# A change to a kernel

A Trainium2 kernel in raw Bass. Each change is traced through the code before it is run; then its result is given, and at the end why.

## The inputs

From the reference program:

~~~python
D_MODEL = 1024
BATCH = 1
SEQ = 256
DEPTH = 2
CTX_LEN = 256
GRID_W = 64
EPS = 1e-6
BR_WIDTH = D_MODEL // 2
N_BRANCH = 3
DA_SUB = 64
DA_VDIM = 2 * DA_SUB
DA_HEADS = BR_WIDTH // DA_VDIM
DA_QK = DA_HEADS * 2 * DA_SUB
BLOCK_Q = 128
ROPE_BASE = 10000.0
ROPE_NF = DA_SUB // 4
HY_WIDTH = BR_WIDTH
HY_SHORT = 3
HY_BANDS = 16
HY_EMB = 1 + 2 * HY_BANDS
HY_HIDDEN = 64
HY_TARGET = 1e-2
HY_FAST_DECAY = 0.3
HY_SLOW_DECAY = 1.5
HY_MIN_DECAY = math.log(HY_TARGET) / HY_SLOW_DECAY
HY_MAX_DECAY = math.log(HY_TARGET) / HY_FAST_DECAY
GM_WIDTH = BR_WIDTH
GM_GROUPS = 8
GM_CHUNK = 128
COL_K = 0
COL_V = COL_K + DA_QK
COL_Q = COL_V + BR_WIDTH
COL_GA = COL_Q + DA_QK
COL_HY = COL_GA + BR_WIDTH
COL_GB = COL_HY + 3 * HY_WIDTH
COL_GM = COL_GB + BR_WIDTH
COL_GC = COL_GM + 2 * GM_WIDTH
COL_MG = COL_GC + BR_WIDTH
COL_END = COL_MG + N_BRANCH * D_MODEL
DEPTH_2 = 1
HEAD_DIM = 64
ROPE_DIM = HEAD_DIM // 4
ROPE_THETA = 500000.0
NORM_EPS = 1e-6
ATTN_SCALE = HEAD_DIM ** -0.5
def setup_inputs(seed=0):
    out = dict(first_inputs(seed))
    for name, value in second_inputs(seed + 1).items():
        if name != "x":
            out[name + "_2"] = value
    return out
def setup_inputs(seed=0):
    import zlib
    import numpy as np
    out = dict(_drawn_inputs(seed))
    spreads = {}
    factors = {'ada_b': 2.77,
     'da_lambda': 6.628,
     'da_subln': 5.5,
     'hy_short_b': 3.892,
     'gm_ln_g': 8.0,
     'gm_ln_b': 8.0,
     'gm_bs': 3.044,
     'nsa_q_gain_2': 6.534,
     'nsa_kc_gain_2': 8.0,
     'nsa_ks_gain_2': 8.0,
     'nsa_kw_gain_2': 8.0,
     'nsa_pe_k_2': 8.0,
     'nsa_pe_v_2': 3.997,
     'moba_q_gain_2': 6.482,
     'moba_k_gain_2': 7.4,
     'g_ple_2': 3.849}
    for name, (base, spread) in spreads.items():
        noise = np.random.default_rng([zlib.crc32(name.encode()), seed]).standard_normal(out[name].shape)
        drawn = base * np.exp(spread * noise) if base else spread * noise
        out[name] = __import__('jax').numpy.asarray(drawn.astype(out[name].dtype))
    for name, factor in factors.items():
        out[name] = (out[name] * factor).astype(out[name].dtype)
    return out
~~~

## The kernel

This version passes the check below. Parts that the changes do not touch are left out, as marked.

~~~python
import math
import numpy as np
import concourse.bass as bass
from concourse import mybir
F32 = mybir.dt.float32
F32R = mybir.dt.float32r
I32 = mybir.dt.int32
ACT = mybir.ActivationFunctionType
ALU = mybir.AluOpType
AXX = mybir.AxisListType.X
P = 128
D = 1024
KT = D // P
TOK = 256
ALL = 2 * TOK
BR = 512
BT = BR // P
HEADS = 4
DEPTH = 2
EPS = 1e-6
# ... lines 21 to 26 stand in the diff
D_FF = 2816
FT = D_FF // P
NCMP = 15
# ... lines 30 to 33 left out
CONST_A = [("pick", P, 2), ("ident", P, P), ("mean_all", P, P), ("eps", P, 1), ("zero", P, 1), ("ones", P, 1), ("mean_col", P, 31),
# ... lines 35 to 41 left out
def pi_parts():
    parts, rest = [], TWO_PI
    for _ in range(3):
        scale = 2.0 ** (8 - math.ceil(math.log2(rest)))
# ... lines 46 to 56 left out
        self.t, self.kind, self.l, self.j, self.n, self.use = t, kind, l, j, n, use
def plan():
    tiles, extra, uses = [], {}, 0
    def add(kind, l, j, n, banks):
        nonlocal uses
        tiles.append(Tile(len(tiles), kind, l, j, n, uses))
        uses += banks
# ... lines 64 to 135 left out
    for pair in range(4):
        for br in range(2):
            add("up", 2, (pair, br), TOK, 2)
    for o in range(KT):
        add("wout2", 2, o, TOK, 1)
    for f in range(FT):
        add("ffg", 2, f, TOK, 0)
# ... lines 143 to 159 stand in the diff
        self.first = {}
        for T in self.tiles:
            self.first.setdefault((T.kind, T.l), T.t)
# ... lines 163 to 168 stand in the diff
            assert key not in self.table, key
            self.table[key] = (sem, self.count[sem])
            return None, 1
        assert self.table[key] == (sem, self.count[sem]), key
        return self.sems[sem], 1
    def at(self, *key):
        if self.dry:
            return None, 0
        sem, value = self.table[key]
        return self.sems[sem], value
    def landing(self, name):
        if self.dry:
            assert name not in self.table
            self.table[name] = 16
            return None, 16
        return self.sems["in_" + name], 16
# ... lines 185 to 188 left out
    def also(self, *key):
        if self.dry:
            self.table[key] = list(self.table.values())[-1]
# ... lines 192 to 199 left out
    def memory(self):
        nc, sb = self.nc, self.sb
        self.G = [nc.alloc_psum_tensor(f"gemm_bank{i}", [P, 512], F32) for i in range(4)]
        self.M = [nc.alloc_psum_tensor(f"misc_bank{i}", [P, 512], F32) for i in range(4)]
# ... lines 204 to 207 left out
        self.hhi = sb("hhi", [P, KT, ALL], F32R)
        self.hlo = sb("hlo", [P, KT, ALL], F32R)
        at = nc.sbuf_base
        self.arena = sb("arena", [P, 24, ALL])
        self.arena_r = nc.alloc_sbuf_tensor_at("arena_r", [P, 24, ALL], F32R, offset=at)
        at = nc.sbuf_base
        self.y = sb("y", [P, 12, ALL])
        self.y_r = nc.alloc_sbuf_tensor_at("y_r", [P, 12, ALL], F32R, offset=at)
        self.tmp = sb("tmp", [P, 5, ALL])
# ... lines 217 to 287 left out
        self.ah = self.arena_r[:, 0:11, :].rearrange("p a (b t) -> p (a b) t", t=TOK)
        self.al = self.arena_r[:, 11:22, :].rearrange("p a (b t) -> p (a b) t", t=TOK)
        self.ph, self.pl = self.arena_r[:, 22, :], self.arena_r[:, 23, :]
        self.out_banks = self.G + self.M
    def three(self, out, w_hi, w_lo, r_hi, r_lo, first, last):
        mm = self.pe.matmul
        mm(out, w_lo, r_hi, start=first, stop=False)
        mm(out, w_hi, r_lo, start=False, stop=False)
        return mm(out, w_hi, r_hi, start=False, stop=last)
    def pe_bank(self, use):
        if use >= 4:
# ... lines 299 to 309 stand in the diff
            self.pe_tile(self.tiles[self.pe_next])
            self.pe_next += 1
    def pe_tile(self, T):
        pe, s = self.pe, T.t % SPLIT
        hi, lo = self.whi[:, s, :], self.wlo[:, s, :]
        lead = T.t == self.first[T.kind, T.l]
        kind, j = T.kind, T.j
# ... lines 317 to 320 left out
        if kind == "ada":
# ... lines 322 to 326 left out
            for kk in range(2):
                c = 32 * ((2 * q + kk) % 4)
# ... lines 329 to 334 stand in the diff
            if j == 0:
                for i in range(ntt):
                    self.pe_bank(T.use + i)
            for kk in range(2):
                k, c = 2 * j + kk, slice(kk * 512, kk * 512 + width)
                for i in range(ntt):
                    tk = slice(i * P, (i + 1) * P)
                    m = self.three(self.G[(T.use + i) % 4][:, 0:width], self.hhi[:, k, tk], self.hlo[:, k, tk], hi[:, c], lo[:, c], k == 0, k == KT - 1)
        elif kind == "term":
# ... lines 344 to 362 left out
        elif kind == "up":
            pair, br = j
            for o in range(2):
                b = self.pe_bank(T.use + o)
                for k in range(BT):
# ... lines 368 to 370 left out
                    m = self.three(b[:, 0:TOK], hi[:, c], lo[:, c], self.hhi[:, br * BT + k, TOK:ALL], self.hlo[:, br * BT + k, TOK:ALL], k == 0, k == BT - 1)
        elif kind == "ffg":
            m = self.pe_feature(T, self.pe_ff_gate(T), hi, lo, ("hn", "g_ffn") if lead else None)
        elif kind == "down":
            if j == 0:
                pe.wait_ge(*self.at("evac", self.tiles[T.t - 1].use))
            pe.wait_ge(*self.at("ffn_lo", j))
            for o in range(KT):
                c = slice(o * P, (o + 1) * P)
                m = self.three(self.out_banks[o][:, 0:TOK], hi[:, c], lo[:, c], self.ah[:, j, :], self.al[:, j, :], j == 0, j == FT - 1)
# ... lines 381 to 393 stand in the diff
        b = self.pe_bank(self.extra["ada", l, g])
        pe.wait_ge(*self.at("rows", l, g))
        for i in range(4):
            m = pe.matmul(b[:, 2 * i:2 * i + 2], self.rows[:, i * P:(i + 1) * P], self.c["pick"], start=True, stop=True)
        m.then_inc(*self.mark("pe_turn", "ada_turn", l, g))
# ... lines 399 to 404 stand in the diff
            if k == KT - 1:
                self.pe_pooled(stage, n)
# ... lines 407 to 415 stand in the diff
        self.pe.matmul(bank, self.c["mean_all"], self.tmp[:, (KT - 1) % 2, 0:n], start=False, stop=True).then_inc(*self.mark("pe_sum", "summed", stage, KT - 1))
    def pe_filter(self, l):
        pe, c = self.pe, self.c
        hid = self.tmp[0:64, 3, 0:TOK]
        for s, (w, src) in enumerate(((c[f"hy_w1{l}"], c["hy_z"]), (c[f"hy_w2{l}"], hid))):
# ... lines 421 to 423 left out
            if l:
                self.pe_tiles(2)
# ... lines 426 to 435 left out
        if l == 0:
            pe.wait_ge(*self.at("rstd", "x0"))
# ... lines 438 to 445 left out
        sq = self.arena[:, 4:8, :]
# ... lines 447 to 455 left out
        for part, src in ((0, self.arena[:, 8:10, :]), (1, self.arena[:, 10:12, :])):
            for ft in range(2):
                bank = self.M[(2 * part + ft) % 4]
# ... lines 459 to 463 left out
        pe.wait_ge(*self.at("evac", self.tiles[self.first["v", l]].use + 3))
# ... lines 465 to 614 left out
        for _ in range(count):
# ... lines 616 to 625 left out
    def pe_att2(self, s):
        i, j, ab = self.steps[s]
        pe, mm = self.pe, self.pe.matmul
        A, B = self.M[2 * ab], self.M[2 * ab + 1]
# ... lines 630 to 632 left out
        for kind, (qt, kt) in enumerate(((j, 6), (j, 7), (8 + j, 12 + j))):
            bank, c = (A, kind * nk) if kind < 2 else (B, 0)
# ... lines 635 to 638 left out
    def pe_att2_turn(self, s):
        i, j, ab = self.steps[s]
        pe, mm = self.pe, self.pe.matmul
        A, B = self.M[2 * ab], self.M[2 * ab + 1]
        pe.wait_ge(*self.at("w2", s))
        for kind, (bank, src) in enumerate(((A, self.E[ab][:, 0, :]), (A, self.E[ab][:, 1, :]), (B, self.E2[:, ab, :]))):
# ... lines 645 to 655 left out
        for kind in range(2):
# ... lines 657 to 661 left out
    def pe_block2(self):
# ... lines 663 to 704 left out
        pe.wait_ge(*self.at("evac", self.tiles[self.first["vsg", 2]].use + 1))
        n = len(self.steps)
        left = 16
        for s in range(n + 1):
# ... lines 709 to 712 left out
            if left:
                self.pe_tiles(1)
                left -= 1
            if s:
                self.pe_att2_values(s - 1)
        self.pe_tiles(8)
        for o in range(KT):
# ... lines 720 to 732 stand in the diff
        pe.wait_ge(*self.at("cmp_silu", which))
        for o in range(2):
            m = pe.transpose(b[:, o * 2 * NCMP:(o + 1) * 2 * NCMP], self.cmp_rows[:, o * P:(o + 1) * P], self.ident[0:2 * NCMP, 0:2 * NCMP])
        m.then_inc(*self.mark("pe_cmp", "cmp_turned", which))
    def tensor_program(self):
        pe = self.pe
        self.pe_next = 0
        self.pe_tiles(4)
# ... lines 741 to 747 left out
    def act_sq(self, stage, k, n, src):
        if k >= 2:
            self.act.wait_ge(*(self.at("pooled", stage, max(1, k - 2)) if stage in POOLED else self.at("summed", stage, k - 2)))
# ... lines 751 to 757 stand in the diff
            act.wait_ge(*self.raw_landed(t))
            if t >= SPLIT:
                act.wait_ge(*self.at("used", t - SPLIT))
            act.activation(self.whi[:, t % SPLIT, :], self.raw[:, t % RAW, :], ACT.Copy).then_inc(*self.mark("tile_hi", "tile_hi", t))
        self.act_next += 1
    def act_tiles(self, n, split=True):
        for _ in range(n):
            if split:
                self.act_hi()
            self.act_tile(self.tiles[self.act_done])
            self.act_done += 1
    def act_tile(self, T):
        act, kind, l, j, n = self.act, T.kind, T.l, T.j, T.n
        b = self.G[T.use % 4]
        if kind == "ada":
            g, q = j
            if q == 3:
                act.wait_ge(*self.at("used", T.t))
                if (l, g) != (0, 0):
                    act.wait_ge(*self.at("ada_turn", l if g else 0, g - 1 if g else 5))
                act.activation(self.rows[:], b[:, :], ACT.Copy).then_inc(*self.mark("act_evac", "evac", T.use))
                self.also("rows", l, g)
        elif kind in ("k", "q", "zc"):
            act.wait_ge(*self.at("used", T.t))
            dst = {"k": self.K, "q": self.Q}[kind][:, j, 0:n] if kind != "zc" else self.Z[:, 4 + j, :]
            act.activation(dst, b[:, 0:n], ACT.Copy).then_inc(*self.mark("act_evac", "evac", T.use))
        elif kind in ("v", "gv", "vm", "vsg"):
            if j == 3:
                act.wait_ge(*self.at("used", T.t))
                for i in range(n // P):
# ... lines 788 to 797 left out
                    m.then_inc(*self.mark("act_evac", "evac", T.use + i))
        elif kind == "hy":
            act.wait_ge(*self.at("used", T.t))
            act.activation(self.arena[:, j, 0:n], b[:, 0:n], ACT.Identity, bias=self.sw[l][:, j, 3:4], scale=self.sw[l][:, j, 1:2]).then_inc(*self.mark("act_hy", "hy_mid", l, j))
        elif kind == "gu":
            act.wait_ge(*self.at("used", T.t))
            act.activation(self.Q[:, j, 0:n], b[:, 0:n], ACT.Gelu).then_inc(*self.mark("act_evac", "evac", T.use))
        elif kind == "gate":
            act.wait_ge(*self.at("used", T.t))
            if j >= 2:
                act.wait_ge(*self.at("gated", l, j - 2))
            th, slot = self.tmp[:, 3 + j % 2, 0:n], 8 * (j // 4) + j % 4
            act.activation(th, b[:, 0:n], ACT.Tanh, scale=0.5).then_inc(*self.mark("act_gate", "gate_tanh", l, j))
            act.wait_ge(*self.at("gate_mul", l, j))
            act.activation(self.arena_r[:, slot, 0:n], th, ACT.Copy, scale=0.5).then_inc(*self.mark("act_gate", "gate_hi", l, j))
        elif kind == "sel":
            act.wait_ge(*self.at("used", T.t))
            act.wait_ge(*self.at("evac", T.use - 2))
            e = T.use % 4
            act.activation(self.tmp[:, e % 2, 0:n], self.M[e][:, 0:n], ACT.Tanh, scale=0.5).then_inc(*self.mark("act_sel", "sel_tanh", T.use))
        elif kind == "wout":
            act.wait_ge(*self.at("used", T.t))
# ... lines 820 to 823 left out
            self.act_sq(("out", l), j, n, b[:, 0:n]).then_inc(*self.mark("act_evac", "evac", T.use))
            self.also("sq", ("out", l), j)
        elif kind == "head":
            act.wait_ge(*self.at("used", T.t))
            if j >= 2:
                act.wait_ge(*self.at("head_ms", j - 2))
            act.activation(self.Z[:, self.SLOTS[j], :], b[:, 0:TOK], ACT.Identity, bias=self.c["zero"], scale=self.c["head_gain"][:, j:j + 1]).then_inc(*self.mark("act_head", "head_z", j))
            act.activation(self.tmp[:, 0, (j % 2) * TOK:(j % 2 + 1) * TOK], b[:, 0:TOK], ACT.Square).then_inc(*self.mark("act_evac", "evac", T.use))
            self.also("head_zsq", j)
        elif kind == "cmp" and j[1] == 3:
            act.wait_ge(*self.at("used", T.t))
            act.activation(self.cmp_rows, b[0:2 * NCMP, 0:256], ACT.Tanh, scale=0.5)
            act.activation(self.cmp_lin, b[0:2 * NCMP, 0:256], ACT.Copy).then_inc(*self.mark("act_evac", "evac", T.use))
        elif kind == "bgate":
            act.wait_ge(*self.at("used", T.t))
            act.activation(self.bsel[j], b[:, 0:TOK], ACT.Tanh, scale=0.5).then_inc(*self.mark("act_evac", "evac", T.use))
        elif kind == "up" and j[1] == 1:
            for o in range(2):
                k = 2 * j[0] + o
                act.wait_ge(*self.at("up_sum", k))
                act.activation(self.hhi[:, k, 0:TOK], self.acc2[:, k, :], ACT.Copy, scale=0.5).then_inc(*self.mark("act_half", "up_hi", k))
        elif kind == "wout2":
            if j >= 2:
# ... lines 847 to 863 stand in the diff
            act.wait_ge(*self.at("hid_arg", l, s))
            act.activation(self.tmp[0:64, 3, 0:TOK], self.tmp[0:64, 3, TOK:ALL], ACT.Sin).then_inc(*self.mark("act_filter", "hid", l, s))
            if l:
                self.act_tiles(2)
            elif s == 0:
                self.act_tiles(4)
                act.wait_ge(*self.landed("x"))
                act.wait_ge(*self.landed("ctx"))
                for k in range(KT):
                    self.act_sq("x0", k, ALL, self.x[:, k, :]).then_inc(*self.mark("act_sq", "sq", "x0", k))
# ... lines 874 to 884 left out
        act.activation(self.hy_rs[:], self.M[0][:, 0:BT], ACT.Sqrt, bias=self.c["zero"]).then_inc(*self.mark("act_filter", "tap_root", l))
        if l:
            self.act_tiles(2)
        for i in range(4):
            act.wait_ge(*self.at("spec_mm", l, i))
            act.activation((self.kre, self.kim)[i // 2][:, i % 2, :], self.M[i][:, :], ACT.Copy).then_inc(*self.mark("act_filter", "kern", l, i))
    def act_exps(self, l, u):
        nkeys, c = self.units(l)[u][0][2], 10 * (u % 2)
        self.act.wait_ge(*self.at("maxima", l, u))
        for m in range(2):
            self.act.activation(self.tmp[:, m, 0:nkeys], self.M[m][:, 0:nkeys], ACT.Exp, bias=self.stat[:, c + 2 + m:c + 3 + m], scale=0.125, accum_out=self.stat[:, c + 4 + m:c + 5 + m]).then_inc(*self.mark("act_exp", "exp", l, u, m))
    def act_attention(self, l):
# ... lines 897 to 899 left out
        for u in range(n):
# ... lines 901 to 904 left out
            act.activation(self.wt[:, 0:nkt, i * P:(i + 1) * P], self.M[2][:, 0:nkt * P].rearrange("p (k q) -> p k q", k=nkt), ACT.Copy).then_inc(*self.mark("act_att", "wt", l, u))
# ... lines 906 to 947 left out
    def act_hn(self, gain):
        for k in range(KT):
            self.act.wait_ge(*self.at("hn_sum", gain, k))
            self.act.activation(self.hhi[:, k, 0:TOK], self.tmp[:, (0, 1, 3, 4)[k % 4], 0:TOK], ACT.Copy).then_inc(*self.mark("act_half", "hn_hi", gain, k))
# ... lines 952 to 974 left out
        act.wait_ge(*self.at("evac", self.tiles[self.act_done - 1].use))
# ... lines 976 to 995 left out
        use = self.extra["turn", which]
# ... lines 997 to 1018 left out
    def act_block2(self):
# ... lines 1020 to 1025 left out
        act.wait_ge(*self.at("evac", self.tiles[self.act_done - 1].use))
        self.act_pair("k", 4)
        self.act_tiles(3 + 4)
        act.wait_ge(*self.at("used", self.tiles[self.act_done - 1].t))
# ... lines 1030 to 1040 left out
        act.activation(self.vc_t[0:NCMP, :], b[0:NCMP, P:2 * P], ACT.Copy).then_inc(*self.mark("act_cmp", "vc"))
# ... lines 1042 to 1045 left out
        act.activation(kc_r, b[:, 0:NCMP], ACT.Sqrt, bias=self.c["eps"]).then_inc(*self.mark("act_head", "hr_root"))
# ... lines 1047 to 1050 left out
        for s in range(n + 1):
# ... lines 1052 to 1057 left out
            if left:
                self.act_tiles(1, split=False)
                left -= 1
            if s:
                i, j, ab = self.steps[s - 1]
                if i and ab:
                    for br, Y in enumerate((self.YN, self.YM)):
                        act.wait_ge(*self.at("y_moba", s - 1))
# ... lines 1066 to 1083 stand in the diff
        act.dma_start(self.const_0, ins["const_0"]).then_inc(*self.landing("const_0"))
        act.dma_start(self.const_a[:], ins["const_a"]).then_inc(*self.landing("const_a"))
        act.wait_ge(*self.landed("const_0"))
        act.activation(self.cond_w[:], self.cond, ACT.Tanh, scale=0.5).then_inc(*self.mark("act_mod", "cond_tanh"))
        act.dma_start(self.x[:, :, 0:TOK], ins["x"]).then_inc(*self.landing("x"))
        act.dma_start(self.x[:, :, TOK:ALL], ins["ctx"]).then_inc(*self.landing("ctx"))
# ... lines 1090 to 1096 stand in the diff
        self.act_filter(0)
        for l in range(DEPTH):
            self.act_block1(l)
        self.act_block2()
        assert self.act_done == len(self.tiles)
    def own(self, ins):
        self.dve_steps += 1
        ins.then_inc(*self.mark("dve_own", "own", self.dve_steps))
        self.dve.wait_ge(*self.at("own", self.dve_steps))
    def dve_rstd(self, stage, n):
        self.dve.wait_ge(*self.at("root", stage))
        self.dve.reciprocal(self.tmp[:, 2, 0:n], self.tmp[:, 2, 0:n]).then_inc(*self.mark("dve_rstd", "rstd", stage))
        self.dve.wait_ge(*self.at("rstd", stage))
    def dve_lo(self):
        t, dve = self.dve_next, self.dve
        if t < len(self.tiles) and self.tiles[t].kind != "ada":
            dve.wait_ge(*self.at("tile_hi", t))
            dve.tensor_tensor(self.wlo[:, t % SPLIT, :], self.raw[:, t % RAW, :], self.whi[:, t % SPLIT, :].bitcast(F32), ALU.subtract).then_inc(*self.mark("tile_lo", "tile_lo", t))
        self.dve_next += 1
    def dve_tiles(self, n, split=True):
        for _ in range(n):
            if split:
                self.dve_lo()
            self.dve_tile(self.tiles[self.dve_done])
            self.dve_done += 1
    def dve_tile(self, T):
        dve, kind, l, j, n = self.dve, T.kind, T.l, T.j, T.n
        b = self.G[T.use % 4]
        if kind == "hy":
# ... lines 1126 to 1130 left out
            dve.scalar_tensor_tensor(o3[:, :, 0:TOK - 1], b3[:, :, 1:TOK], sw[:, j, 2:3], o3[:, :, 0:TOK - 1], ALU.mult, ALU.add).then_inc(*self.mark("dve_evac", "evac", T.use))
        elif kind == "gate":
            th, slot = self.tmp[:, 3 + j % 2, 0:n], 8 * (j // 4) + j % 4
            dve.wait_ge(*self.at("gate_tanh", l, j))
            self.own(dve.scalar_tensor_tensor(th, th, 1.0, b[:, 0:n], ALU.add, ALU.mult))
            dve.tensor_tensor(th, th, self.y[:, j, 0:n], ALU.mult).then_inc(*self.mark("dve_gate", "gate_mul", l, j))
            dve.wait_ge(*self.at("gate_hi", l, j))
            dve.scalar_tensor_tensor(self.arena_r[:, slot + 4, 0:n], th, 0.5, self.arena_r[:, slot, 0:n].bitcast(F32), ALU.mult, ALU.subtract).then_inc(*self.mark("dve_evac", "evac", T.use))
            self.also("gated", l, j)
        elif kind == "sel":
            br, pair, o = j
            th, acc = self.tmp[:, T.use % 2, 0:n], self.y[:, 2 * pair + o, 0:n]
            dve.wait_ge(*self.at("sel_tanh", T.use))
            if br == 0:
                dve.scalar_tensor_tensor(acc, th, 1.0, b[:, 0:n], ALU.add, ALU.mult).then_inc(*self.mark("dve_evac", "evac", T.use))
            else:
                self.own(dve.scalar_tensor_tensor(th, th, 1.0, b[:, 0:n], ALU.add, ALU.mult))
                dve.tensor_tensor(acc, acc, th, ALU.add).then_inc(*self.mark("dve_evac", "evac", T.use))
# ... lines 1149 to 1151 left out
        elif kind == "cmp" and j[1] == 3:
            dve.wait_ge(*self.at("evac", T.use))
            dve.scalar_tensor_tensor(self.cmp_rows, self.cmp_rows, 1.0, self.cmp_lin, ALU.add, ALU.mult).then_inc(*self.mark("dve_cmp", "cmp_silu", j[0]))
        elif kind == "up":
            pair, br = j
            dve.wait_ge(*self.at("used", T.t))
            for o in range(2):
                k = 2 * pair + o
                dst = self.tmp[:, o, 0:TOK] if br else self.acc2[:, k, :]
                dve.scalar_tensor_tensor(dst, self.bsel[br * 8 + k], 1.0, self.G[(T.use + o) % 4][:, 0:TOK], ALU.add, ALU.mult).then_inc(*self.mark("dve_evac", "evac", T.use + o))
            if br:
                dve.wait_ge(*self.at("evac", T.use + 1))
                for o in range(2):
                    k = 2 * pair + o
                    dve.tensor_tensor(self.acc2[:, k, :], self.acc2[:, k, :], self.tmp[:, o, 0:TOK], ALU.add).then_inc(*self.mark("dve_up", "up_sum", k))
                    dve.wait_ge(*self.at("up_hi", k))
                    dve.scalar_tensor_tensor(self.hlo[:, k, 0:TOK], self.acc2[:, k, :], 0.5, self.hhi[:, k, 0:TOK].bitcast(F32), ALU.mult, ALU.subtract).then_inc(*self.mark("dve_half", "merged", 2, k))
# ... lines 1169 to 1192 stand in the diff
        self.dve.tensor_copy(self.mods[l][:, 4 * g:4 * g + 4, :], self.G[use % 4][:, 0:8].rearrange("p (m s) -> p m s", s=2)).then_inc(*self.mark("dve_evac", "evac", use))
    def dve_sine(self, arg, k, big=False, shift=0.0):
        v = self.dve
        for stage in ([4096.0] if big else []) + [1.0]:
            sh = shift if stage == 1.0 else 0.0
            self.own(v.tensor_scalar(k, arg, 1.0 / (TWO_PI * stage), sh / TWO_PI, ALU.mult, ALU.add))
            self.own(v.tensor_scalar(k, k, MAGIC, None, ALU.add))
            self.own(v.tensor_scalar(k, k, MAGIC, None, ALU.subtract))
# ... lines 1201 to 1205 left out
    def dve_filter(self, l):
# ... lines 1207 to 1231 left out
        else:
            for k in range(KT):
                m = v.tensor_tensor(a[:, 12 + k, :], self.x[:, k, :], self.tmp[:, 2, :], ALU.mult)
            m.then_inc(*self.mark("dve_x", "normed"))
# ... lines 1236 to 1258 left out
        v.wait_ge(*self.at("evac", self.tiles[self.first["v", l]].use + 3))
# ... lines 1260 to 1302 left out
    def dve_conv(self, l):
        v, seqs = self.dve, 1 if l else 2
        n = seqs * TOK
        hy, bias = self.arena[:, 0:12, :], self.c[f"hy_bias{l}"]
        spec, t0, t1 = hy[:, 8:12, :], self.tmp[:, 0, :], self.tmp[:, 1, :]
        v.wait_ge(*self.at("evac", self.tiles[self.first["hy", l] + 11].use))
# ... lines 1309 to 1344 left out
            v.wait_ge(*self.at("evac", self.tiles[self.first["gv", l]].use + t))
# ... lines 1346 to 1413 left out
    def dve_hn(self, gain):
        v, slots = self.dve, (0, 1, 3, 4)
        self.dve_rstd({"g_mix": ("res", 1)}.get(gain, gain), TOK)
        for k in range(KT + 1):
            if k < KT:
                t = self.tmp[:, slots[k % 4], 0:TOK]
                v.scalar_tensor_tensor(t, self.x[:, k, 0:TOK], self.c[gain][:, k:k + 1], self.tmp[:, 2, 0:TOK], ALU.mult, ALU.mult).then_inc(*self.mark("dve_h", "hn_sum", gain, k))
            if k:
                q = k - 1
                v.wait_ge(*self.at("hn_hi", gain, q))
                v.tensor_tensor(self.hlo[:, q, 0:TOK], self.tmp[:, slots[q % 4], 0:TOK], self.hhi[:, q, 0:TOK].bitcast(F32), ALU.subtract).then_inc(*self.mark("dve_half", "hn", gain, q))
# ... lines 1425 to 1443 left out
            v.scalar_tensor_tensor(self.hlo[:, k, 0:n], self.y[:, k, 0:n], 0.5, self.hhi[:, k, 0:n].bitcast(F32), ALU.mult, ALU.subtract).then_inc(*self.mark("dve_half", "merged", l, k))
# ... lines 1445 to 1451 left out
            v.tensor_tensor(self.x[:, k, 0:n], self.x[:, k, 0:n], self.arena[:, k, 0:n], ALU.add).then_inc(*self.mark("dve_x", "x_new", l, k))
# ... lines 1453 to 1506 left out
                v.scalar_tensor_tensor(self.hlo[:, br * BT + j, TOK:ALL], Y[:, j, :], 1.0, self.hhi[:, br * BT + j, TOK:ALL].bitcast(F32), ALU.mult, ALU.subtract).then_inc(*self.mark("dve_half", "att_lo", j, br))
    def dve_block2(self):
# ... lines 1509 to 1535 left out
        v.wait_ge(*self.at("evac", self.tiles[self.first["vsg", 2]].use + 1))
# ... lines 1537 to 1547 left out
        for s in range(n + 1):
# ... lines 1549 to 1553 left out
            if left:
                self.dve_tiles(1, split=False)
                left -= 1
            if s:
                self.dve_att2_values(s - 1)
# ... lines 1559 to 1574 stand in the diff
        v.wait_ge(*self.at("cond_tanh"))
        self.own(v.scalar_tensor_tensor(self.cond_w[:], self.cond_w[:], 1.0, self.cond, ALU.add, ALU.mult))
        v.tensor_scalar(self.cond_w[:], self.cond_w[:], 0.5, None, ALU.mult).then_inc(*self.mark("dve_mod", "cond_silu"))
# ... lines 1578 to 1585 left out
        for _ in range(AHEAD):
# ... lines 1587 to 1594 left out
    def pool_sums(self, stage, n):
        pool, acc = self.pool, self.sq_sum[:, 0:n]
        pool.wait_ge(*self.at("sq", stage, 0))
        for k in range(1, KT - 1):
            pool.wait_ge(*self.at("sq", stage, k))
            if k > 1:
                pool.wait_ge(*self.at("pooled", stage, k - 1))
            pool.tensor_tensor(acc, self.tmp[:, 0, 0:n] if k == 1 else acc, self.tmp[:, k % 2, 0:n], ALU.add).then_inc(*self.mark("pool_sum", "pooled", stage, k))
    def gpsimd_program(self):
        pool, ins = self.pool, self.ins
        pool.dma_start(self.const_b[:], ins["const_b"]).then_inc(*self.landing("const_b"))
        for l in range(DEPTH):
            if l:
                pool.wait_ge(*self.at("x_new", l - 1, KT - 1))
            pool.dma_start(self.hy_w3, ins[f"hy_w3{l}"]).then_inc(*self.landing(f"hy_w3{l}"))
            pool.dma_start(self.decay, ins["hy_decay"]).then_inc(*self.landing(f"hy_decay{l}"))
            if l == 0:
                pool.dma_start(self.dft, ins["dft"]).then_inc(*self.landing("dft"))
                pool.dma_start(self.idft, ins["idft"]).then_inc(*self.landing("idft"))
                pool.dma_start(self.pos[:], ins["pos"]).then_inc(*self.landing("pos"))
            pool.wait_ge(*self.at("conv_y", l, 0 if l else 1, BT - 1))
            pool.dma_start(self.ln_g, ins[f"ln_g{l}"]).then_inc(*self.landing(f"ln_g{l}"))
            pool.dma_start(self.ln_b, ins[f"ln_b{l}"]).then_inc(*self.landing(f"ln_b{l}"))
            pool.dma_start(self.gm_ws, ins[f"gm_ws{l}"]).then_inc(*self.landing(f"gm_ws{l}"))
            pool.dma_start(self.gm_bs, ins[f"gm_bs{l}"]).then_inc(*self.landing(f"gm_bs{l}"))
            self.pool_sums(("out", l), TOK if l else ALL)
        pool.wait_ge(*self.at("x_new", DEPTH - 1, KT - 1))
        pool.dma_start(self.head_spread, ins["head_spread"]).then_inc(*self.landing("head_spread"))
        pool.dma_start(self.ck_w2, ins["ck_w2"]).then_inc(*self.landing("ck_w2"))
        pool.dma_start(self.cv_w2, ins["cv_w2"]).then_inc(*self.landing("cv_w2"))
        pool.dma_start(self.ple, ins["ple"]).then_inc(*self.landing("ple"))
        self.pool_sums("g_ffn", TOK)
    def sync_program(self):
        sp = self.sp
        for T in self.tiles:
# ... lines 1630 to 1639 stand in the diff
        self.scalar_program()
        self.vector_program()
        self.gpsimd_program()
        self.sync_program()
def program(nc, ins, out):
    k = Kernel(nc, ins, out)
    k.pe = k.act = k.dve = k.pool = k.sp = Tally()
# ... lines 1647 to 1651 left out
    k.pe, k.act, k.dve, k.pool, k.sp = nc.tensor, nc.scalar, nc.vector, nc.gpsimd, nc.sync
# ... lines 1653 to 1663 left out
def _layout(i):
    tiles = []
# ... lines 1666 to 1707 left out
    tiles.append(_rows(w[:, 2328:2840]))
    vsg = np.zeros((D, 512), w.dtype)
    vsg[:, 0:128], vsg[:, 128:256], vsg[:, 256:280] = w[:, 896:1024], w[:, 1152:1280], w[:, 1280:1304]
    tiles.append(_rows(vsg))
    tiles.append(_columns(w[:, 2840:4888]))
    ups = [_columns(u).reshape(4, 2, P, BR).transpose(0, 2, 1, 3).reshape(4, P, 1024) for u in (i["w_up_nsa_2"][0][heads], i["w_up_moba_2"][0])]
    tiles.append(np.stack(ups, axis=1).reshape(8, P, 1024))
    tiles.append(_columns(i["w_out_2"][0]))
    f = i["w_ffn_in_2"][0]
# ... lines 1717 to 1724 stand in the diff
    a["cond"] = np.zeros((P, KT, 32), np.float32)
    a["cond"][:, :, 0], a["cond"][:, :, 1] = _vec(i["c"][0]), _vec(i["c_ctx"])
    a["pick"] = np.tile(np.eye(32, dtype=np.float32)[:, 0:2], (4, 1))
# ... lines 1728 to 1784 left out
    sp = np.zeros((32, 14, P), f)
# ... lines 1786 to 1795 left out
        packed, at = np.zeros((P, sum(c for _, _, c in parts)), f), 0
# ... lines 1797 to 1812 left out
~~~

## The check

Each version is built for the chip and then run in the instruction-level simulator with its race detector on. The run must end, and the outputs must be finite and agree with the reference within bounds. A version can fail by a data race, a semaphore race, a deadlock, NaN or inf, wrong values, a read of memory that it has not written, or a refusal by the build. The simulator fills memory that was never written with NaN and refuses most reads of bytes that still belong to an earlier tile.

## Change 1, to the kernel above

~~~diff
--- before.py
+++ after.py
@@ -21,6 +21,7 @@
 RAW = 4
 SPLIT = 4
 AHEAD = 2
+AHEAD_HI = 3
 FILL = [([1, 4, 1, 4, 1, 4, 1, 4, 1, 1, 1, 1, 1, 1, 1, 0], [0] * 16), ([1] * 8, [0, 1, 0, 1, 0, 1, 0, 0])]
 LN_FILL = [[2, 2, 0, 0], [2, 2]]
 MIX_FILL = [[4, 4, 0, 0], [0, 0]]
@@ -143,17 +144,16 @@
         add("ffu", 2, f, TOK, 1)
     for f in range(FT):
         add("down", 2, f, TOK, 0)
+    for g in range(2):
+        add("pproj", 2, g, TOK, 0)
     for o in range(KT):
         add("pgate", 2, o, TOK, 1)
-    for g in range(2):
-        add("pproj", 2, g, TOK, 0)
     return tiles, extra
 POOLED = (("out", 0), ("out", 1), "g_ffn")
 class Kernel:
     SLOTS = [0, 1, 2, 3, 6, 7] + list(range(8, 16))
     SPREAD = (4, 5, 10, 11, 12, 13)
     LATE_ADA = ((0, 4), (0, 5), (1, 0), (1, 1))
-    DORDER = (4, 0, 1, 2, 3, 5, 6, 7)
     def __init__(self, nc, ins, out):
         self.nc, self.ins, self.out = nc, ins, out
         self.tiles, self.extra = plan()
@@ -163,6 +163,10 @@
         self.sems, self.count, self.table, self.dry = {}, {}, {}, True
         self.steps = [(i, j, ab) for i in range(2) for j in range(4) for ab in range(2)]
         self.memory()
+        up, gate = self.tiles[self.first["ffu", 2]].use, self.tiles[self.first["pgate", 2]].use
+        self.sum_bank = {"g_ffn": self.M[(up + 2) % 4], "g_ple": self.G[(gate + 3) % 4]}
+        last = (gate + 3) % 4
+        self.DORDER = [last, 4, 5, 6, 7] + [o for o in range(4) if o != last]
     def mark(self, sem, *key):
         self.count[sem] = self.count.get(sem, 0) + 1
         if self.dry:
@@ -299,11 +303,15 @@
             self.pe.wait_ge(*self.at("evac", use - 4))
         return self.G[use % 4]
     def pe_feature(self, T, bank, hi, lo, begun=None, col=0):
-        for k in range(KT):
+        at = TOK if T.kind in ("ffg", "ffu") else 0
+        tk = slice(at, at + T.n)
+        for i in range(KT):
+            k = i
             if begun:
+                k = self.DORDER[i] if T.kind == "pgate" else i
                 self.pe.wait_ge(*self.at(*begun, k))
             c = slice(col + k * P, col + (k + 1) * P)
-            m = self.three(bank[:, 0:T.n], hi[:, c], lo[:, c], self.hhi[:, k, 0:T.n], self.hlo[:, k, 0:T.n], k == 0, k == KT - 1)
+            m = self.three(bank[:, 0:T.n], hi[:, c], lo[:, c], self.hhi[:, k, tk], self.hlo[:, k, tk], i == 0, i == KT - 1)
         return m
     def pe_tiles(self, n):
         for _ in range(n):
@@ -329,6 +337,8 @@
                 m = pe.matmul(self.G[T.use % 4][c:c + 32, :], self.cond_w[:, 2 * q + kk, :], self.raw[:, T.t % RAW, kk * BR:(kk + 1) * BR], start=(q < 2), stop=(q >= 2), tile_position=(0, c))
         elif kind in ("k", "q", "hy", "gu", "gate", "zc", "head", "bgate", "wout", "wout2", "ffu", "pgate"):
             begun = {"k": ("h", T.l), "wout": ("merged", T.l), "zc": ("hn", "g_mix"), "wout2": ("merged", 2), "pgate": ("hn", "g_ple")}.get(kind)
+            if kind == "pgate" and j == 3:
+                pe.wait_ge(*self.at("rstd", "g_ple"))
             m = self.pe_feature(T, self.pe_bank(T.use), hi, lo, begun if lead else None)
         elif kind in ("v", "gv", "vm", "vsg"):
             ntt, width = T.n // P, 280 if kind == "vsg" else 512
@@ -381,13 +391,13 @@
         elif kind == "pproj":
             if j == 0:
                 pe.wait_ge(*self.at("ple_lo"))
-            else:
-                pe.wait_ge(*self.at("ple_mul", 3))
             for o in range(4):
+                if j == 0:
+                    pe.wait_ge(*self.at("down_r", 4 + o))
                 for k in range(2):
                     c = slice((o * 2 + k) * P, (o * 2 + k + 1) * P)
                     t = slice(k * TOK, (k + 1) * TOK)
-                    m = self.three(self.M[o][:, 0:TOK], hi[:, c], lo[:, c], self.ph[:, t], self.pl[:, t], k == 0, k == 1)
+                    m = self.three(self.M[o][:, j * TOK:(j + 1) * TOK], hi[:, c], lo[:, c], self.ph[:, t], self.pl[:, t], k == 0, k == 1)
         m.then_inc(*self.mark("tile_used", "used", T.t))
     def pe_turn(self, l, g):
         pe = self.pe
@@ -399,6 +409,8 @@
     def pe_ff_gate(self, T):
         if T.use >= 4:
             self.pe.wait_ge(*self.at("evac", T.use - 4))
+        if T.j == 2:
+            self.pe.wait_ge(*self.at("rstd", "g_ffn"))
         return self.M[T.use % 4]
     def pe_sum(self, stage, k, n, first=None, last=None):
         if stage in POOLED:
@@ -407,9 +419,9 @@
             return
         first, last = k == 0 if first is None else first, k == KT - 1 if last is None else last
         self.pe.wait_ge(*self.at("sq", stage, k))
-        self.pe.matmul(self.M[0][:, 0:n], self.c["mean_all"], self.tmp[:, k % 2, 0:n], start=first, stop=last).then_inc(*self.mark("pe_sum", "summed", stage, k))
+        self.pe.matmul(self.sum_bank.get(stage, self.M[0])[:, 0:n], self.c["mean_all"], self.tmp[:, k % 2, 0:n], start=first, stop=last).then_inc(*self.mark("pe_sum", "summed", stage, k))
     def pe_pooled(self, stage, n):
-        bank = self.M[0][:, 0:n]
+        bank = self.sum_bank.get(stage, self.M[0])[:, 0:n]
         self.pe.wait_ge(*self.at("pooled", stage, KT - 2))
         self.pe.matmul(bank, self.c["mean_all"], self.sq_sum[:, 0:n], start=True, stop=False)
         self.pe.wait_ge(*self.at("sq", stage, KT - 1))
@@ -720,13 +732,20 @@
             self.pe_tiles(1)
             if o:
                 self.pe_sum("g_ffn", o - 1, TOK)
+        self.pe_tiles(1)
         self.pe_sum("g_ffn", KT - 1, TOK)
-        self.pe_tiles(2 * FT + FT)
-        for i in range(KT):
+        self.pe_tiles(2 * FT - 1 + FT)
+        self.pe_tiles(1)
+        for i in range(3):
             self.pe_sum("g_ple", i, TOK)
-        pe.wait_ge(*self.at("dacc", 7))
-        self.pe_tiles(KT)
-        self.pe_tiles(2)
+        self.pe_tiles(1)
+        for i in range(3, 7):
+            self.pe_sum("g_ple", i, TOK)
+        for o in range(4):
+            pe.wait_ge(*self.at("down_r", o))
+        self.pe_tiles(1)
+        self.pe_sum("g_ple", 7, TOK)
+        self.pe_tiles(KT - 1)
     def pe_cmp_turn(self, which):
         pe = self.pe
         b = self.pe_bank(self.extra["turn", which])
@@ -751,7 +770,7 @@
         return self.act.activation(self.tmp[:, k % 2, 0:n], src, ACT.Square)
     def act_root(self, stage, n):
         self.act.wait_ge(*self.at("summed", stage, KT - 1))
-        self.act.activation(self.tmp[:, 2, 0:n], self.M[0][:, 0:n], ACT.Sqrt, bias=self.c["eps"]).then_inc(*self.mark("act_root", "root", stage))
+        self.act.activation(self.tmp[:, 2, 0:n], self.sum_bank.get(stage, self.M[0])[:, 0:n], ACT.Sqrt, bias=self.c["eps"]).then_inc(*self.mark("act_root", "root", stage))
     def act_hi(self):
         t, act = self.act_next, self.act
         if t < len(self.tiles) and self.tiles[t].kind != "ada":
@@ -847,17 +866,21 @@
                 act.wait_ge(*self.at("pooled", "g_ffn", max(1, j - 2)))
             act.wait_ge(*self.at("evac", T.use))
             act.activation(self.tmp[:, j % 2, 0:TOK], self.x[:, j, 0:TOK], ACT.Square).then_inc(*self.mark("act_sq", "sq", "g_ffn", j))
-        elif kind == "ffu":
-            th = self.tmp[:, T.use % 2, 0:TOK]
-            act.wait_ge(*self.at("used", T.t - 1))
+            act.activation(self.hhi[:, j, TOK:ALL], self.x[:, j, 0:TOK], ACT.Copy, scale=self.c["g_ffn"][:, j:j + 1]).then_inc(*self.mark("act_half", "hn_hi", "g_ffn", j))
+        elif kind == "ffg":
+            if j == 0:
+                self.act_root("g_ffn", TOK)
+            act.wait_ge(*self.at("ffn_g", j))
             if j >= 2:
                 act.wait_ge(*self.at("ffn_lo", j - 2))
-            act.activation(th, self.M[T.use % 4][:, 0:TOK], ACT.Tanh, scale=0.5).then_inc(*self.mark("act_ffn", "ffn_tanh", j))
+            act.activation(self.tmp[:, T.use % 2, TOK:ALL], self.tmp[:, T.use % 2, 0:TOK], ACT.Tanh, scale=0.5).then_inc(*self.mark("act_ffn", "ffn_tanh", j))
+        elif kind == "ffu":
+            th = self.tmp[:, T.use % 2, TOK:ALL]
             act.wait_ge(*self.at("ffn_mul", j))
             act.activation(self.ah[:, j, :], th, ACT.Copy, scale=0.5).then_inc(*self.mark("act_ffn", "ffn_hi", j))
         elif kind == "pgate":
-            act.wait_ge(*self.at("used", T.t))
-            act.activation(self.y[:, j, 0:TOK], b[:, 0:TOK], ACT.Tanh, scale=0.5).then_inc(*self.mark("act_evac", "evac", T.use))
+            act.wait_ge(*self.at("evac", T.use))
+            act.activation(self.y[:, j, 0:TOK], self.y[:, j, 0:TOK], ACT.Tanh, scale=0.5).then_inc(*self.mark("act_ple", "ple_tanh", j))
     def act_filter(self, l):
         act, a = self.act, self.arena
         for s in range(2):
@@ -1066,18 +1089,18 @@
                         act.activation(self.hhi[:, br * BT + j, TOK:ALL], Y[:, j, :], ACT.Copy).then_inc(*self.mark("act_half", "att_hi", j, br))
         self.act_tiles(8)
         self.act_tiles(KT)
-        self.act_root("g_ffn", TOK)
-        self.act_hn("g_ffn")
-        self.act_tiles(3 * FT)
-        for i, o in enumerate(self.DORDER):
-            act.wait_ge(*self.at("dacc", i))
-            self.act_sq("g_ple", i, TOK, self.x[:, o, 0:TOK]).then_inc(*self.mark("act_sq", "sq", "g_ple", i))
+        self.act_tiles(2 * FT)
         act.wait_ge(*self.landed("ple"))
         act.activation(self.ph, self.ple, ACT.Copy).then_inc(*self.mark("act_half", "ple_hi"))
+        self.act_tiles(FT)
+        for i, o in enumerate(self.DORDER):
+            act.wait_ge(*self.at("dacc", o))
+            act.activation(self.hhi[:, o, 0:TOK], self.x[:, o, 0:TOK], ACT.Copy, scale=self.c["g_ple"][:, o:o + 1]).then_inc(*self.mark("act_half", "hn_hi", "g_ple", o))
+            self.act_sq("g_ple", i, TOK, self.x[:, o, 0:TOK]).then_inc(*self.mark("act_sq", "sq", "g_ple", i))
+            if i in (4, 7):
+                self.act_tiles(1)
         self.act_root("g_ple", TOK)
-        self.act_hn("g_ple")
         self.act_tiles(KT)
-        self.act_tiles(2)
     def scalar_program(self):
         act, ins = self.act, self.ins
         self.act_next = self.act_done = 0
@@ -1090,7 +1113,7 @@
         for l in range(DEPTH):
             act.wait_ge(*self.at("lam_sum", l))
             act.activation(self.lam_e[l][:, 0:2], self.lam_e[l][:, 0:2], ACT.Exp).then_inc(*self.mark("act_mod", "lam_exp", l))
-        for _ in range(AHEAD):
+        for _ in range(AHEAD_HI):
             self.act_hi()
         self.act_tiles(4)
         act.wait_ge(*self.landed("const_b"))
@@ -1169,24 +1192,41 @@
         elif kind == "wout2":
             dve.wait_ge(*self.at("used", T.t))
             dve.tensor_tensor(self.x[:, j, 0:TOK], self.x[:, j, 0:TOK], b[:, 0:TOK], ALU.add).then_inc(*self.mark("dve_evac", "evac", T.use))
+            if j:
+                self.dve_half("g_ffn", j - 1, TOK)
+        elif kind == "ffg":
+            if j == 0:
+                self.dve_rstd("g_ffn", TOK)
+            dve.wait_ge(*self.at("used", T.t))
+            dve.tensor_tensor(self.tmp[:, T.use % 2, 0:TOK], self.M[T.use % 4][:, 0:TOK], self.tmp[:, 2, 0:TOK], ALU.mult).then_inc(*self.mark("dve_ffn", "ffn_g", j))
         elif kind == "ffu":
-            th = self.tmp[:, T.use % 2, 0:TOK]
+            gr, th = self.tmp[:, T.use % 2, 0:TOK], self.tmp[:, T.use % 2, TOK:ALL]
             dve.wait_ge(*self.at("ffn_tanh", j))
-            self.own(dve.scalar_tensor_tensor(th, th, 1.0, self.M[T.use % 4][:, 0:TOK], ALU.add, ALU.mult))
+            self.own(dve.scalar_tensor_tensor(th, th, 1.0, gr, ALU.add, ALU.mult))
             dve.wait_ge(*self.at("used", T.t))
-            dve.tensor_tensor(th, th, b[:, 0:TOK], ALU.mult).then_inc(*self.mark("dve_ffn", "ffn_mul", j))
-            dve.wait_ge(*self.at("ffn_hi", j))
-            dve.scalar_tensor_tensor(self.al[:, j, :], th, 0.5, self.ah[:, j, :].bitcast(F32), ALU.mult, ALU.subtract).then_inc(*self.mark("dve_evac", "evac", T.use))
-            self.also("ffn_lo", j)
-        elif kind == "pproj":
+            dve.tensor_tensor(th, th, b[:, 0:TOK], ALU.mult).then_inc(*self.mark("dve_evac", "evac", T.use))
+            self.also("ffn_mul", j)
+            if j:
+                self.dve_ffn_lo(j - 1)
+        elif kind == "pgate":
+            if j == 0:
+                self.dve_rstd("g_ple", TOK)
             dve.wait_ge(*self.at("used", T.t))
-            for o in range(4):
-                k = 4 * j + o
-                yk, xk = self.y[:, k, 0:TOK], self.x[:, k, 0:TOK]
-                dve.wait_ge(*self.at("evac", self.tiles[self.first["pgate", 2] + k].use))
-                dve.scalar_tensor_tensor(yk, yk, 1.0, self.M[o][:, 0:TOK], ALU.add, ALU.mult).then_inc(*self.mark("dve_ple", "ple_mul", k))
-                dve.wait_ge(*self.at("ple_mul", k))
-                dve.scalar_tensor_tensor(xk, yk, 0.5, xk, ALU.mult, ALU.add).then_inc(*self.mark("dve_out", "out", k))
+            dve.tensor_tensor(self.y[:, j, 0:TOK], b[:, 0:TOK], self.tmp[:, 2, 0:TOK], ALU.mult).then_inc(*self.mark("dve_evac", "evac", T.use))
+            if j:
+                self.dve_out(j - 1)
+    def dve_out(self, k):
+        yk, xk = self.y[:, k, 0:TOK], self.x[:, k, 0:TOK]
+        self.dve.wait_ge(*self.at("ple_tanh", k))
+        self.own(self.dve.scalar_tensor_tensor(yk, yk, 1.0, self.M[k % 4][:, (k // 4) * TOK:(k // 4 + 1) * TOK], ALU.add, ALU.mult))
+        self.dve.scalar_tensor_tensor(xk, yk, 0.5, xk, ALU.mult, ALU.add).then_inc(*self.mark("dve_out", "out", k))
+    def dve_ffn_lo(self, f):
+        th = self.tmp[:, self.tiles[self.first["ffu", 2] + 2 * f].use % 2, TOK:ALL]
+        self.dve.wait_ge(*self.at("ffn_hi", f))
+        self.dve.scalar_tensor_tensor(self.al[:, f, :], th, 0.5, self.ah[:, f, :].bitcast(F32), ALU.mult, ALU.subtract).then_inc(*self.mark("dve_half", "ffn_lo", f))
+    def dve_half(self, gain, k, at):
+        self.dve.wait_ge(*self.at("hn_hi", gain, k))
+        self.dve.scalar_tensor_tensor(self.hlo[:, k, at:at + TOK], self.x[:, k, 0:TOK], self.c[gain][:, k:k + 1], self.hhi[:, k, at:at + TOK].bitcast(F32), ALU.mult, ALU.subtract).then_inc(*self.mark("dve_half", "hn", gain, k))
     def dve_turned(self, l, g):
         use = self.extra["ada", l, g]
         self.dve.wait_ge(*self.at("ada_turn", l, g))
@@ -1559,16 +1599,29 @@
         v.wait_ge(*self.at("evac", self.tiles[self.dve_done - 1].use))
         self.dve_tiles(8)
         self.dve_tiles(KT)
-        self.dve_hn("g_ffn")
-        self.dve_tiles(3 * FT)
-        v.wait_ge(*self.at("used", self.dve_done - 1))
-        for i, o in enumerate(self.DORDER):
-            v.tensor_tensor(self.x[:, o, 0:TOK], self.x[:, o, 0:TOK], self.out_banks[o][:, 0:TOK], ALU.add).then_inc(*self.mark("dve_x", "dacc", i))
+        self.dve_half("g_ffn", KT - 1, TOK)
+        self.dve_tiles(2 * FT)
+        self.dve_ffn_lo(FT - 1)
         v.wait_ge(*self.at("ple_hi"))
         v.scalar_tensor_tensor(self.pl, self.ple, 1.0, self.ph.bitcast(F32), ALU.mult, ALU.subtract).then_inc(*self.mark("dve_half", "ple_lo"))
-        self.dve_hn("g_ple")
+        self.dve_tiles(FT)
+        v.wait_ge(*self.at("used", self.dve_done - 1))
+        self.dve_tiles(2)
+        for i in range(KT + 1):
+            if i < KT:
+                o = self.DORDER[i]
+                if i >= 2:
+                    v.wait_ge(*self.at("dacc", self.DORDER[i - 2]))
+                v.tensor_tensor(self.tmp[:, 3 + i % 2, 0:TOK], self.out_banks[o][:, 0:TOK], self.tmp[:, 2, 0:TOK], ALU.mult).then_inc(*self.mark("dve_out", "down_r", o))
+            if i:
+                o = self.DORDER[i - 1]
+                v.wait_ge(*self.at("down_r", o))
+                v.tensor_tensor(self.x[:, o, 0:TOK], self.x[:, o, 0:TOK], self.tmp[:, 3 + (i - 1) % 2, 0:TOK], ALU.add).then_inc(*self.mark("dve_x", "dacc", o))
+            if i >= 2:
+                self.dve_half("g_ple", self.DORDER[i - 2], 0)
+        self.dve_half("g_ple", self.DORDER[-1], 0)
         self.dve_tiles(KT)
-        self.dve_tiles(2)
+        self.dve_out(KT - 1)
     def vector_program(self):
         v = self.dve
         self.dve_next = self.dve_done = self.dve_steps = 0
@@ -1630,10 +1683,10 @@
             if T.t >= RAW:
                 sp.wait_ge(*self.at("used" if self.tiles[T.t - RAW].kind == "ada" else "tile_lo", T.t - RAW))
             sp.dma_start(self.raw[:, T.t % RAW, :], self.ins["stream"][T.t]).then_inc(*self.raw_sem(T.t))
-        for g in range(2):
-            sp.wait_ge(*self.at("out", 4 * g + 3))
-            sp.dma_start(self.out[:, 4 * g:4 * g + 4, :], self.x[:, 4 * g:4 * g + 4, 0:TOK]).then_inc(*self.landing(f"out{g}"))
-        for g in range(2):
+        for g, (a, b) in enumerate(((0, 4), (4, 7), (7, 8))):
+            sp.wait_ge(*self.at("out", b - 1))
+            sp.dma_start(self.out[:, a:b, :], self.x[:, a:b, 0:TOK]).then_inc(*self.landing(f"out{g}"))
+        for g in range(3):
             sp.wait_ge(*self.landed(f"out{g}"))
     def programs(self):
         self.tensor_program()
@@ -1717,8 +1770,8 @@
     g, u = _columns(f[:, :D_FF]), _columns(f[:, D_FF:])
     tiles.append(np.stack([g, u], axis=1).reshape(2 * FT, P, D))
     tiles.append(i["w_ffn_out_2"][0].reshape(FT, P, D))
+    tiles.append(i["w_ple_proj_2"][0].reshape(2, P, 2, 4, P).transpose(2, 1, 3, 0, 4).reshape(2, P, 1024))
     tiles.append(_columns(i["w_ple_gate_2"][0]))
-    tiles.append(i["w_ple_proj_2"][0].reshape(2, P, 2, 4, P).transpose(2, 1, 3, 0, 4).reshape(2, P, 1024))
     a = {"stream": np.concatenate(tiles)}
     assert len(a["stream"]) == len(plan()[0]), a["stream"].shape
     a["x"], a["ctx"] = _feat(i["x"][0]), _feat(i["ctx"][0])
~~~

### Trace

1. Hunks in order.
- Constants: new `AHEAD_HI = 3`; `AHEAD = 2` stays.
- Plan: `pproj` (2 tiles) now precedes `pgate` (8 tiles), and the stacked stream is swapped to match.
- Init: `sum_bank` puts the g_ffn and g_ple sums in an M bank and a G bank; `DORDER` becomes an instance list.
- `pe_feature`: ffg/ffu read `hhi/hlo[:, k, TOK:ALL]`; pgate's first tile runs k in DORDER.
- pgate 3 and ffg 2 wait for rstd.
- `pproj` writes the two halves of M[0..3].
- PE tail: sums interleaved with ffg 0, pproj 0, pproj 1 and pgate 0.
- ACT: gains folded into Copy; wout2, ffg, ffu and pgate branches rewritten; the tail loop over DORDER calls `act_tiles(1)` at i 4 and 7.
- DVE: the same kinds rewritten; helpers `dve_out`, `dve_ffn_lo`, `dve_half`; the tail calls `dve_tiles(2)` before the `down_r`/`dacc` loop.
- SP: three output DMAs.

2. Bank numbers. Let U be the use of ffu 0 and a = U % 4. ffg j writes M[(a+j)%4] and ffu j writes G[(a+j)%4]. down and pproj add 0 uses, so pgate 0 has use U+22 and bank G[(a+2)%4]; pgate 3 has G[(a+1)%4]. `sum_bank["g_ffn"]` is M[(a+2)%4], and `sum_bank["g_ple"]` is G[(a+1)%4], whose index is `last`.

3. Does the g_ffn sum collide with an ffg tile? PE order is wout2 0..7, ffg 0 in M[a], the sum in M[a+2], ffu 0, ffg 1 in M[a+1], then ffg 2 in M[a+2] behind `self.at("rstd", "g_ffn")`. DVE's reciprocal follows ACT's root, the sum's only reader, so ffg 2 comes after the read.

4. Is `hhi[:, j, TOK:ALL]` free when wout2 j overwrites it? The up tiles read it, and they precede wout2 on PE. MATMULs complete in program order, as the Trainium skill's TensorE page states. ACT writes after `evac` of wout2 j, which follows `used`. wout2 itself reads columns 0:TOK only. `dve_half` reads x after `hn_hi`, which follows DVE's own evac through ACT, so the same-engine write is covered.

5. FFN loop, trip j=0: DVE scales M[a] by `tmp[:, 2, 0:TOK]` into tmp[use%2, 0:TOK]; ACT tanhs it into TOK:ALL; DVE forms (th+1)*gr with `own`, then multiplies by G and marks evac/ffn_mul; ACT writes ah. Trip j=1 uses the other slot, then runs `dve_ffn_lo(0)`. At trip j=2 ACT waits for `ffn_lo` 0 before overwriting the slot; DVE issued that in ffu 1, earlier than ffg 2. At j=21 `dve_ffn_lo(21)` follows outside, before PE's down 21 waits for it. `also` follows its evac mark directly, so the alias names that count.

6. Can the old sums at tmp[0..1] still be in use when ffg 0 writes them? `rstd` follows root, which follows `summed` 7, the last PE read; the pool sums precede it. `ph` and `pl` are arena slots 22 and 23, apart from ah/al in 0..21, so their earlier production does not overwrite FFN data.

7. Now the lookahead. ACT starts with `for _ in range(AHEAD_HI): self.act_hi()`, and each split tile calls `act_hi` once before `act_tile`. When ACT begins tile t it splits tile t+3, which waits `used` t-1. At ffg 0 that is wout2 7, already needed. At ffg 1 it is ffu 0, which depends on evac of wout2 and on `tile_lo`, produced ahead by DVE. No block appears there. The fill calls inside the attention loop are left out; the 16 `split=False` tiles imply 16 matching splits on each engine, but those lines are not printed.

8. DVE's prologue is `for _ in range(AHEAD):`, with its body left out; the natural body, paired with `dve_tiles`, is `dve_lo`. When DVE begins tile t it then handles tile t+2, and `dve_lo` waits `self.at("tile_hi", t)` for that tile.

9. Apply both at the tail. Let N be the index of pproj 0, so N+1 is pproj 1, N+2 pgate 0, N+3 pgate 1. ACT executes `act_tiles(2 * FT)`, ph, `act_tiles(FT)`. Its last down tile, N-1, splits tile N+2, so ACT leaves with act_done = N, act_next = N+3, and `tile_hi` marked only through pgate 0.

10. ACT's next statement in the tail is the DORDER loop. Trip i=0 waits `self.at("dacc", o)` for o = last. Tile N+3 is split only when `if i in (4, 7): self.act_tiles(1)` is reached at i=4, after five dacc waits.

11. DVE executes `dve_tiles(FT)`: its last call, at tile N-1, does lo of N+1. It waits `used` of N-1, which PE reaches. Then `self.dve_tiles(2)`:
- first pass: `dve_lo` for N+2 waits `tile_hi` pgate 0, available from step 9;
- second pass: `dve_lo` for N+3 waits `tile_hi` pgate 1, not yet issued by ACT.
The first `dacc` mark stands in the loop after this call. DVE's queue is strict FIFO, so the dacc loop cannot pass the blocked instruction.

12. Can another engine break the cycle? PE's pproj 0 waits `self.at("down_r", 4)`, also after DVE's block. SP's load of tile N+3 waits `tile_lo` of N-1, which is done, so the raw data lands but nobody splits it. Pool has finished. ACT waits for DVE's dacc, DVE waits for ACT's tile_hi of pgate 1.

13. Could the count be one larger in the unseen lines? ACT would need to be four ahead, or DVE only one ahead. The `kind != "ada"` skip does not affect N+3, and `t < len(self.tiles)` holds since pgate has eight tiles. Nothing printed grants a fourth split; the left-out lines are the only place left.

14. Remaining places. The g_ple sum in G[last] starts after `sq` 0, which follows dacc and `down_r` of that bank, first in DORDER. PE waits `down_r` 0..3 before pgate 0. pgate 3 waits rstd g_ple before reusing the bank. pproj 1's `start=True` clears bits, not data, by the PSUM page, so the first half survives. Column packing and `DORDER` accumulation agree: start at i == 0, stop at i == 7. The three output ranges 0:4, 4:7, 7:8 cover all rows once.

15. Weighing: buffers and banks close, but the split lookahead does not: DVE asks for `tile_hi` of pgate 1 before its first dacc, while ACT splits that tile only after five daccs. On the printed counts this stops on every schedule. The forecast is a deadlock; the doubt is the left-out split calls.

Verdict before the run: it deadlocks (chance of passing: 24 in 100).

### Result

The version deadlocked.

~~~text
DeadlockException: Deadlock detected!
simulate(): machine quiescent with 61 timeline(s) still parked — deadlock:
  core 0 I-11749: parked on SemWait { wait: SyncWait { sync_type: semaphore, id: 135, ant_name: Some("dve_x"), wait_mode: sem_ge_imm, wait_value: Some(18), wait_reg: None }, receive_overhead_ns: 8 }
  core 0 I-14770: parked on SemWait { wait: SyncWait { sync_type: semaphore, id: 116, ant_name: Some("tile_hi"), wait_mode: sem_ge_imm, wait_value: Some(310), wait_reg: None }, receive_overhead_ns: 7 }
[cut]
~~~

## Trying a fix

Step 11 found it. I-14770 waiting for `tile_hi` 310 is likely DVE's `dve_lo` for pgate 1; I-11749 waiting for `dve_x` 18 is likely ACT's first `dacc`. The second pass of `dve_tiles(2)` must follow the `dacc` marks that release ACT's split.

~~~diff
--- before.py
+++ after.py
@@ -1607,5 +1607,5 @@
         self.dve_tiles(FT)
         v.wait_ge(*self.at("used", self.dve_done - 1))
-        self.dve_tiles(2)
+        self.dve_tiles(1)
         for i in range(KT + 1):
             if i < KT:
@@ -1621,4 +1621,5 @@
                 self.dve_half("g_ple", self.DORDER[i - 2], 0)
         self.dve_half("g_ple", self.DORDER[-1], 0)
+        self.dve_tiles(1)
         self.dve_tiles(KT)
         self.dve_out(KT - 1)
~~~

DVE still prepares pgate 0 before the loop, then marks all `dacc` values. ACT splits pgate 1 at trip 4 and pgate 2 at trip 7, so both later `dve_lo` calls find their `tile_hi`. The total of two pproj tiles stays. PE needs pgate 1 only after pgate 0 and sum 7. The remaining risk is a race or wrong value in the tail, which the deadlock kept from running. Chance of passing: 84 in 100.

The patched version passed the check.

The run confirms that moving one `dve_tiles(1)` past the loop cures the deadlock and uncovers no second fault; the patched version was not run on a chip. Both waits were read as likely, on left-out marks and DVE's left-out prologue body. The patch gives up splitting pgate 1's low half before the loop. The call could likely stand inside it from trip 5, untested. Neither hunk was tested alone.

## Why change 1 failed

The rule comes from the code: a wait is met only if some queue can still reach its increment. ACT's split of pgate 1 stands behind five `dacc` waits, so no wait in front of any of DVE's first five `dacc` marks may need it; here the wait stood in front of the first. The kernel before the change ran its `dacc` loop directly after the down tiles, with no split between.

A chip would likely hang as well: the hang page of the Trainium skill lists unsatisfiable semaphore waits among the usual causes of a hang (not run).

The trace in hindsight. The forecast was right, and by the real cause. Steps 9 to 11 decided it, and step 12 closed the cycle by ruling out PE, SP and Pool.

Step 7 ("imply 16 matching splits") and step 8 ("the natural body") rested on left-out lines, and step 13 left that doubt open. The deadlock, and the pass once the second call stood after the loop, bear out the lookaheads that those steps assumed. The bank and buffer closures of steps 2 to 6 and 14 are supported by the patched version passing with those parts as they were.

To carry over. When a change gives two engines different split lookaheads and moves tile calls around a handshake loop, write down the furthest tile each has split at the loop's entry, and check that no wait, ahead of the loop or inside it, asks for a split that the other engine makes only after a mark that stands behind that wait.
